# A change to a kernel

A Trainium2 kernel in raw Bass for eight cores. Each change is traced through the code before it is run; then its result is given, and at the end why.

## The inputs

From the reference program:

~~~python
D_MODEL = 1024
BATCH = 4
SEQ = 8192
DEPTH = 1
D_MIX = D_MODEL
D_POOL = D_MIX // 2
D_CONV = D_MIX - D_POOL
POOL_WINDOWS = (2, 4, 8, 16)
N_POOL_GROUPS = len(POOL_WINDOWS)
POOL_GROUP_W = D_POOL // N_POOL_GROUPS
CONV_WIDTH = 31
LN_EPS = 1e-5
DEEPNORM_ALPHA = (2.0 * DEPTH) ** 0.25
DEEPNORM_BETA = (8.0 * DEPTH) ** -0.25
IN_SPLITS = (D_POOL, D_POOL, 2 * D_CONV, D_CONV)
D_IN = sum(IN_SPLITS)
def setup_inputs(seed: int = 0) -> dict:
    key = jax.random.key(seed)
    ks = jax.random.split(key, 20)
    f32 = jnp.float32
    nrm = lambda k, shape, s: (jax.random.normal(k, shape, f32) * s)
    inputs = {
        "x": nrm(ks[0], (BATCH, SEQ, D_MODEL), 1.0),
        "c": nrm(ks[1], (BATCH, D_MODEL), 1.0),
        "w_ada": nrm(ks[2], (D_MODEL, 3 * D_MODEL), 0.5 * D_MODEL ** -0.5),
        "b_ada": nrm(ks[3], (3 * D_MODEL,), 0.01),
        "w_in": nrm(ks[4], (D_MODEL, D_IN), D_MODEL ** -0.5),
        "b_in": nrm(ks[5], (D_IN,), 0.01),
        "w_pool": nrm(ks[6], (N_POOL_GROUPS, POOL_GROUP_W, POOL_GROUP_W), DEEPNORM_BETA * POOL_GROUP_W ** -0.5),
        "b_pool": nrm(ks[7], (N_POOL_GROUPS, POOL_GROUP_W), 0.01),
        "ls_pool": 1.0 + nrm(ks[8], (D_POOL,), 0.02),
        "w_dw": nrm(ks[9], (CONV_WIDTH, 1, D_CONV), CONV_WIDTH ** -0.5),
        "b_dw": nrm(ks[10], (D_CONV,), 0.01),
        "ln_conv_g": 1.0 + nrm(ks[11], (D_CONV,), 0.02),
        "ln_conv_b": nrm(ks[12], (D_CONV,), 0.01),
        "w_pw": nrm(ks[13], (D_CONV, D_CONV), DEEPNORM_BETA * D_CONV ** -0.5),
        "b_pw": nrm(ks[14], (D_CONV,), 0.01),
        "w_out": nrm(ks[15], (D_MIX, D_MODEL), DEEPNORM_BETA * D_MIX ** -0.5),
        "b_out": nrm(ks[16], (D_MODEL,), 0.01),
        "ln_post_g": 1.0 + nrm(ks[17], (D_MODEL,), 0.02),
        "ln_post_b": nrm(ks[18], (D_MODEL,), 0.01),
    }
    return inputs
~~~

## The kernel

This version passes the check below. Parts that the changes do not touch are left out, as marked.

~~~python
import numpy as np
from contextlib import ExitStack
import concourse.bass as bass
import concourse.mybir as mybir
from concourse.bass_utils import run_bass_kernel_spmd
F32 = mybir.dt.float32
BF16 = mybir.dt.bfloat16
AF = mybir.ActivationFunctionType
ALU = mybir.AluOpType
AX = mybir.AxisListType
D = 1024
DIN = 2560
SEQ = 8192
NCORES = 8
TOK = 4096
TT = 512
NSUB = TT // 128
NT = TOK // TT
# ... lines 19 to 29 left out
EPS = 1e-5
POOLW = (2, 4, 8, 16)
C_C, C_BIN, C_BPOOL, C_LS, C_LNG, C_LNB, C_BPW, C_MASK, C_INVC, C_BADA, C_BDW = (
# ... lines 33 to 39 stand in the diff
    "d_win0", "d_win1", "d_win2", "d_win3", "d_win4", "d_wpool", "d_wpw", "d_gpb", "d_wout",
    "d_v8", "d_cn", "d_ht",
# ... lines 42 to 48 stand in the diff
)
def pf_groups():
    order = [("mod", 0, 0)]
    for k in range(NT):
        b = k - 1
        order += [("sig", k, j) for j in range(4)]
        if k == 0:
            order += [("sigh", 0, j) for j in range(4)]
        order += [("a", k, j) for j in range(4)]
        if k == 0:
            order += [("ah", 0, j) for j in range(4)]
# ... lines 60 to 79 stand in the diff
    return order
def freed_by(key):
    kind, k, i = key
    if kind in ("u", "za", "sig", "zb"):
        return kind, 4 * k + i + 1
    if kind in ("uh", "sigh", "gate"):
# ... lines 86 to 101 left out
def build_nc():
    nc = bass.Bass("TRN2", target_bir_lowering=False)
    def din(name, shape):
        return nc.dram_tensor(name, shape, F32, kind="ExternalInput").ap()
# ... lines 106 to 114 left out
    w_out = din("w_out", [D, D])
    y = nc.dram_tensor("y", [TOK, D], F32, kind="ExternalOutput").ap()
    with ExitStack() as es:
        def sb(name, shape, dt):
            return es.enter_context(nc.sbuf_tensor(name, shape, dt))
        def ps(name, shape, dt):
            return es.enter_context(nc.psum_tensor(name, shape, dt))
        S = {n: es.enter_context(nc.semaphore(n)) for n in SEMS}
        colt = sb("colt", [128, NCOL], F32)
        bprow = sb("bprow", [128, D], BF16)
        gpbt = sb("gpbt", [128, 2 * D], F32)
# ... lines 126 to 132 left out
        modcol = sb("modcol", [128, 16], F32)
        zcol = sb("zcol", [128, 16], BF16)
        bmask = sb("bmask", [128, 4], F32)
        win = sb("win", [128, 8, DIN], BF16)
        wout = sb("wout", [128, 8, D], BF16)
        wpw = sb("wpw", [128, 4, 512], BF16)
# ... lines 139 to 147 stand in the diff
        ubuf = sb("ubuf", [128, 4, W], F32)
        scr = [sb("scr%d" % i, [128, W], F32) for i in range(2)]
        vsrc = sb("vsrc", [128, NPH, 4, VW], BF16)
        v8 = sb("v8", [128, 8, 4, VW], BF16)
# ... lines 152 to 165 left out
        yb, ya, szb, sza, pooled, lnv, sig = [av(i) for i in range(7)]
        xnf = xn[:].rearrange("p a b -> p (a b)")
        ybl, yal = [xnf[:, i * 4 * TT:(i + 1) * 4 * TT].rearrange("p (a b) -> p a b", b=TT) for i in range(2)]
        def ybk(k):
# ... lines 170 to 175 stand in the diff
        hTh = pooled[:, 0, 0:8 * HL].rearrange("p (c t) -> p c t", t=HL)
        hsig = pooled[:, 1, 0:4 * HL].rearrange("p (c t) -> p c t", t=HL)
        xnh = pooled[0:HL].rearrange("p a b -> p (a b)")[:, D:2 * D]
        rep = yb.rearrange("p a b -> p (a b)")[:, 0:D].rearrange("p (c n) -> p c n", n=128)
        pF = [ps("pF%d" % i, [128, 512], F32) for i in range(8)]
        pT = [pF[6 + i][:].bitcast(BF16) for i in range(2)]
# ... lines 182 to 186 left out
        before = {}
# ... lines 188 to 190 left out
        def bank(kind, k, i):
            return pF[place[kind, k, i]]
        def col(c, n=1):
            return colt[:, c:c + n]
        def phases(ap):
            return ap.rearrange("p (t q) -> p q t", q=NPH)
        identf = scr[1][:, 0:128]
        blkf = scr[1][:, 128:256].rearrange("p (a b) -> p a b", b=NC16)
        repi = scr[1][:, 256:256 + NC16]
        wtabt = ubuf[:].rearrange("p a b -> p (a b)").bitcast(BF16)[:, 0:32 * ND * NPH]
# ... lines 201 to 215 stand in the diff
            i = n - 4 * (NT - 1)
            if i < 0:
                r = n % NF
# ... lines 219 to 224 left out
        def sp(e):
            def load_x(n):
                xt, _, _, _, _, _, sem, _, last = xslot(n)
                if last is not None:
                    e.wait_ge(S["xn"], last + 1)
                if n == 0:
                    e.dma_start(out=xt[0:HL, :], in_=x[0:HL, :]).then_inc(S[sem], 16)
                else:
                    r0 = HL + (n - 1) * 128
                    e.dma_start(out=xt, in_=x[r0:r0 + 128, :]).then_inc(S[sem], 16)
            def load_f(n):
                ft, _, _, _, _, _, sem, _, st, _ = fslot(n)
                i = n - 4 * (NT - 1)
                if i == 3:
                    e.wait_ge(S["pooled"], 4 * NT)
                elif i >= 0:
                    e.wait_ge(S["xn"], 4 * NT + 1)
                elif n >= NF:
                    e.wait_ge(S[st], 16 * (n // NF))
# ... lines 244 to 247 left out
            def store(n):
                ft, _, _, _, _, _, _, _, st, _ = fslot(n)
                i = n - 4 * (NT - 1)
                if i < 2:
                    e.wait_ge(S["aff"], n + 1)
                    e.dma_start(out=y[n * 128:(n + 1) * 128, :], in_=ft).then_inc(S[st], 16)
                else:
                    for h in range(2):
                        e.wait_ge(S["affd"], 2 * (i - 2) + h + 1)
                        e.dma_start(out=y[n * 128:(n + 1) * 128, h * 512:(h + 1) * 512],
                                    in_=ft[:, h * 512:(h + 1) * 512]).then_inc(S[st], 16)
            def to_phases(k):
# ... lines 260 to 262 left out
                else:
                    e.wait_ge(S["halov"], k)
                    e.wait_ge(S["cv"], 4 * k)
# ... lines 266 to 268 left out
            def transpose_x(k):
                e.wait_ge(S["ip"], 20 * k)
                e.wait_ge(S["xn"], 5 + 4 * k)
                for s in range(NSUB):
                    e.dma_start_transpose(out=hT[:, :, s * 128:(s + 1) * 128],
                                          in_=xn[:, s, :]).then_inc(S["d_ht"], 16)
            def to_channels(k):
                e.wait_ge(S["cnorm"], k + 1)
                for q in range(NPH):
                    e.dma_start(out=cnb[:, q].rearrange("p j t -> p (j t)"),
                                in_=cbf[NC16 * q:NC16 * (q + 1)].rearrange("p (g j) t -> p g (j t)", j=4)
                                ).then_inc(S["d_cn"], 16)
# ... lines 281 to 291 stand in the diff
                    store(4 * (b - 1) + 3)
                if b >= 0:
                    for s in range(4):
# ... lines 295 to 298 left out
                if k == NT - 1:
                    for s in range(3):
                        load_f(4 * k + s)
                if 0 < k < NT - 1:
# ... lines 303 to 308 stand in the diff
                    load_f(4 * k + 3)
                if b >= 0:
                    store(4 * b)
# ... lines 312 to 317 left out
            for r in range(NF):
                e.wait_ge(S["d_st%d" % r], 16 * (NT - 1))
            for r in range(4):
                e.wait_ge(S["d_stl%d" % r], 16 if r < 2 else 32)
        def pe(e):
            def take(kind, k, i):
                if before[kind, k, i] is not None:
                    sem, count = freed_by(before[kind, k, i])
                    e.wait_ge(S[sem], count)
                return bank(kind, k, i)
            def transposes(k, q):
                if q == 0:
                    e.wait_ge(S["xn"], 5 + 4 * k)
# ... lines 331 to 334 left out
                if q >= 2:
                    if k == 0:
                        e.wait_ge(S["htr"], 2 * (q - 1))
                    else:
                        e.wait_ge(S["ht"], 8 * (k - 1) + 2 * (q - 1))
                for c in (2 * q, 2 * q + 1):
                    for s in range(NSUB):
                        ins = e.transpose(
                            out=pT[q % 2][:, (c % 2) * 512 + s * 128:(c % 2) * 512 + (s + 1) * 128],
                            in_=xn[:, s, c * 128:(c + 1) * 128], identity=ident[:])
                ins.then_inc(S["tr"], 1)
            def in_proj(kind, k, i, m):
                if k == 0:
# ... lines 348 to 354 stand in the diff
                                   start=(kc == 0), stop=(kc == 7))
                ins.then_inc(S["ip"], 1)
            def in_proj_halo(kind, i, m):
                e.wait_ge(S["htm"], 16)
# ... lines 359 to 364 left out
            def conv(k, i):
                if i == 0:
                    e.wait_ge(S["d_v8"], 128 * (k + 1))
                if k == 0:
                    e.wait_ge(S["wconv"], 2 * i + 2)
# ... lines 370 to 376 left out
                ins.then_inc(S["cv"], 1)
            def stats(k):
                e.wait_ge(S["cvo"], 4 * k + 4)
                bk = take("st", k, 0)
                for gr in range(32):
                    e.matmul(bk[:, 0:NV], lhsT=blk[:], rhs=cbf[:, gr, :], start=(gr == 0), stop=(gr == 31))
                e.wait_ge(S["csq"], 4 * k + 4)
                for gr in range(32):
                    ins = e.matmul(bk[:, NV:2 * NV], lhsT=blk[:], rhs=csq[:, gr, :],
                                   start=(gr == 0), stop=(gr == 31))
                ins.then_inc(S["st"], 1)
# ... lines 388 to 403 left out
            def out_proj(b, i):
                s, h = i // 2, i % 2
                if i == 0:
                    e.wait_ge(S["yb"], 4 * b + 4)
                    e.wait_ge(S["ya"], 4 * b + 4)
                    if b == 0:
                        e.wait_ge(S["fold"], 8)
                        e.wait_ge(S["bprow"], 2)
                bk = take("op", b, i)
                for kc in range(8):
                    lhs = (yak(b)[:, kc, s * 128:(s + 1) * 128] if kc < 4
                           else ybk(b)[:, kc - 4, s * 128:(s + 1) * 128])
                    e.matmul(bk[:], lhsT=lhs, rhs=wout[:, kc, h * 512:(h + 1) * 512], start=(kc == 0), stop=False)
                e.matmul(bk[:], lhsT=onesbf[:], rhs=bprow[:, h * 512:(h + 1) * 512],
                         start=False, stop=True).then_inc(S["op"], 1)
            e.wait_ge(S["init"], 1)
            e.wait_ge(S["xn"], 1)
# ... lines 421 to 428 left out
            e.wait_ge(S["init"], 5)
            e.matmul(bk[:, 0:16], lhsT=ident[:], rhs=zcol[:], start=True, stop=False)
            for kc in range(8):
                e.wait_ge(S["d_wa%d" % kc], 16)
# ... lines 433 to 435 left out
            ins.then_inc(S["mod"], 1)
            for k in range(NT):
# ... lines 438 to 450 left out
                if k == 1:
                    e.wait_ge(S["rep"], 8)
                    e.wait_ge(S["d_wg"], 16)
                    for h in range(2):
                        bk = take("gate", 0, h)
                        for kc in range(8):
# ... lines 457 to 481 stand in the diff
                        stats(k)
                        for i in range(2, 8):
                            out_proj(b, i)
# ... lines 485 to 496 stand in the diff
                        group_linear(k, g)
                    out_proj(b, 6)
                    out_proj(b, 7)
                    for i in range(8):
                        out_proj(k, i)
        def act(e):
            def norm_x(n):
                xt, _, _, _, rs, nm, _, _, _ = xslot(n)
                np_ = HL if n == 0 else 128
                dst = xnh if n == 0 else xn[:, (n - 1) % 4, :]
                t = (n - 1) // 4
                if t == 1 or t == 2:
                    e.wait_ge(S["tr"], 4 * t)
                elif t > 2:
                    e.wait_ge(S["d_ht"], 64 * (t - 2))
                e.wait_ge(S["l_nm"], n + 1)
                e.activation(out=dst, in_=xt[0:np_, :], func=AF.Identity, bias=nm[0:np_, :],
                             scale=rs[0:np_, :]).then_inc(S["xn"], 1)
            def std_x(n):
                _, _, mv, ve_, _, _, _, _, _ = xslot(n)
                np_ = HL if n == 0 else 128
                e.wait_ge(S["l_mv"], n + 1)
                e.activation(out=ve_[0:np_, :], in_=mv[0:np_, 1:2], func=AF.Sqrt, bias=epst[0:np_, :],
                             scale=1.0).then_inc(S["l_ve"], 1)
            def h_out(k, c):
                e.wait_ge(S["tr"], 4 * k + c // 2 + 1)
                if c == 0:
                    e.wait_ge(S["ip"], 20 * k)
                e.activation(out=hT[:, c, :], in_=pT[(c // 2) % 2][:, (c % 2) * 512:(c % 2 + 1) * 512],
                             func=AF.Identity, bias=modcol[:, c:c + 1],
                             scale=modcol[:, 8 + c:9 + c]).then_inc(S["ht"], 1)
            def modulate(k):
                e.wait_ge(S["d_ht"], 64 * (k - 1))
                for c in range(8):
                    e.activation(out=hT[:, c, :], in_=hT[:, c, :], func=AF.Identity, bias=modcol[:, c:c + 1],
# ... lines 532 to 540 stand in the diff
                if k > 0:
                    e.wait_ge(S["halou"], k)
                e.activation(out=ubuf[:, j, HU:W], in_=bank("u", k, j)[:], func=AF.Identity, bias=col(C_BIN + j),
# ... lines 544 to 548 left out
            def za_out(k, j):
                e.wait_ge(S["ip"], 20 * k + 12 + j + 1)
                if k > 0:
                    e.wait_ge(S["ya"], 4 * (k - 1) + j + 1)
                e.activation(out=sza[:, j, :], in_=bank("za", k, j)[:], func=AF.Silu, bias=col(C_BIN + 4 + j),
                             scale=1.0).then_inc(S["za"], 1)
            def zb_out(k, j):
                e.wait_ge(S["ip"], 20 * k + 16 + j + 1)
                if k > 0:
                    e.wait_ge(S["yb"], 4 * (k - 1) + j + 1)
                e.activation(out=szb[:, j, :], in_=bank("zb", k, j)[:], func=AF.Silu, bias=col(C_BIN + 16 + j),
                             scale=1.0).then_inc(S["zb"], 1)
            def std_c(k):
                e.wait_ge(S["var"], k + 1)
                e.activation(out=ve[:], in_=ve[:], func=AF.Sqrt, bias=epst[:], scale=1.0).then_inc(S["std"], 1)
            def lnv_out(k, j):
                e.wait_ge(S["d_cn"], 128 * (k + 1))
                e.activation(out=lnv[:, j, :].rearrange("p (q t) -> p q t", q=NPH), in_=cnb[:, :, j, :],
                             func=AF.Silu, bias=col(C_LNB + j),
                             scale=col(C_LNG + j)).then_inc(S["lnv"], 1)
            def final(n):
                ft, _, _, _, rs, nm, _, _, _, _ = fslot(n)
                e.wait_ge(S["f_nm"], n + 1)
                e.activation(out=ft, in_=ft, func=AF.Identity, bias=nm, scale=rs).then_inc(S["fin"], 1)
            def std_f(i):
                _, _, mv, ve_, _, _, _, _, _, _ = fslot(4 * (NT - 1) + i)
                e.wait_ge(S["f_mv"], 4 * (NT - 1) + i + 1)
                e.activation(out=ve_, in_=mv[:, 1:2], func=AF.Sqrt, bias=epst[:], scale=1.0).then_inc(S["f_std"], 1)
            e.wait_ge(S["d_cols"], 16)
            e.activation(out=siluc[:], in_=col(C_C, 8), func=AF.Silu).then_inc(S["siluc"], 1)
            e.activation(out=siluc16[:], in_=col(C_C, 8), func=AF.Silu).then_inc(S["siluc"], 1)
            e.wait_ge(S["init"], 4)
# ... lines 581 to 594 left out
            for c in range(8):
                e.wait_ge(S["tr"], c // 2 + 1)
                e.activation(out=hT[:, c, :], in_=pT[(c // 2) % 2][:, (c % 2) * 512:(c % 2 + 1) * 512],
                             func=AF.Identity).then_inc(S["htr"], 1)
            for k in range(NT):
                b = k - 1
                nx = 1 + 4 * (k + 1)
                more = k + 1 < NT
# ... lines 603 to 608 left out
                if k == 0:
                    for j in range(4):
                        e.wait_ge(S["iph"], j + 1)
                        e.activation(out=hsig[:, j, :], in_=bank("sigh", 0, j)[:, 0:HL], func=AF.Sigmoid,
                                     bias=col(C_BIN + 12 + j), scale=1.0).then_inc(S["sigh"], 1)
                if b >= 1:
                    final(4 * (b - 1) + 3)
# ... lines 616 to 621 stand in the diff
                        e.wait_ge(S["iph"], 8 + m + 1)
                        e.activation(out=ubuf[:, m, 0:HU], in_=bank("uh", 0, m)[:, HL - HU:HL], func=AF.Identity,
                                     bias=bmask[:, m:m + 1], scale=col(C_MASK)).then_inc(S["uh"], 1)
                    norm_x(nx)
                u_out(k, 0)
                if more:
                    norm_x(nx + 1 if k == 0 else nx + 2)
                u_out(k, 1)
                u_out(k, 2)
# ... lines 631 to 670 stand in the diff
            final(4 * (b - 1) + 2)
            final(4 * (b - 1) + 3)
            std_f(0)
            final(4 * b)
# ... lines 675 to 678 left out
        def dve(e):
# ... lines 680 to 685 left out
            def stats_x(n):
                xt, st, mv, _, _, _, sem, cnt, last = xslot(n)
                np_ = HL if n == 0 else 128
                e.wait_ge(S[sem], cnt)
                e.bn_stats(out=st[0:np_, 0, :], in_=xt[0:np_, 0:512])
                chain(e.bn_stats(out=st[0:np_, 1, :], in_=xt[0:np_, 512:1024]))
                if last is not None:
                    e.wait_ge(S["xn"], last + 1)
                chained()
                e.bn_aggr(out=mv[0:np_, :], in_=st[0:np_].rearrange("p a b -> p (a b)")).then_inc(S["l_mv"], 1)
            def nm_x(n):
# ... lines 697 to 701 left out
                e.wait_ge(S["l_mv"], n + 1)
                e.tensor_scalar(out=nm[0:np_, :], in0=mv[0:np_, 0:1], scalar1=rs[0:np_, :], scalar2=-1.0,
                                op0=ALU.mult, op1=ALU.mult).then_inc(S["l_nm"], 1)
            def glu(k, j):
                e.wait_ge(S["ip"], 20 * k + 4 + j + 1)
                e.wait_ge(S["sig"], 4 * k + j + 1)
# ... lines 708 to 714 stand in the diff
                e.wait_ge(S["zb"], 4 * b + mo + 1)
                if 0 < b < NT - 1:
                    e.wait_ge(S["op"], 8 * b)
                e.scalar_tensor_tensor(out=ybk(b)[:, mo, :].rearrange("p (t q) -> p t q", q=NPH),
                                       in0=bank("pw", b, mo)[:].rearrange("p (q t) -> p t q", q=NPH),
                                       scalar=col(C_BPW + mo),
                                       in1=szb[:, mo, :].rearrange("p (t q) -> p t q", q=NPH),
                                       op0=ALU.add, op1=ALU.mult).then_inc(S["yb"], 1)
            def ya_out(k, g):
                e.wait_ge(S["gl"], 4 * k + g + 1)
# ... lines 725 to 730 stand in the diff
                e.wait_ge(S["cv"], 4 * k + i + 1)
                if k > 0:
                    e.wait_ge(S["pw"], 4 * k)
                e.tensor_tensor(out=cbf[:, 8 * i:8 * i + 8, :],
                                in0=bank("cv", k, i)[:].rearrange("p (g t) -> p g t", t=NV),
                                in1=colt[:, C_BDW + 8 * i:C_BDW + 8 * i + 8].unsqueeze(2).broadcast_to([128, 8, NV]),
                                op=ALU.add).then_inc(S["cvo"], 1)
            def pooled_out(k, g):
# ... lines 739 to 746 left out
                if k == 0:
# ... lines 748 to 751 left out
                    chain(e.tensor_tensor(out=tmph[:, 0:16], in0=sums[:, HU:HU + 16],
                                          in1=colt[:, C_INVC + 16 * g:C_INVC + 16 * g + 16], op=ALU.mult))
                    chained()
# ... lines 755 to 760 stand in the diff
                if k > 0:
                    e.wait_ge(S["cnorm"], k)
                chain(e.tensor_copy(out=meansb[:], in_=bk[:, 0:NV]))
# ... lines 764 to 773 left out
                e.tensor_tensor(out=cbf[:], in0=cbf[:],
                                in1=rstd[:].unsqueeze(1).broadcast_to([128, 32, NV]),
                                op=ALU.mult).then_inc(S["cnorm"], 1)
            def residual(b, i):
                n, h = 4 * b + i // 2, i % 2
                ft, st, mv, _, _, _, sem, cnt, _, last = fslot(n)
                half = ft[:, h * 512:(h + 1) * 512]
                e.wait_ge(S["op"], 8 * b + i + 1)
                e.wait_ge(S[sem], cnt)
                e.scalar_tensor_tensor(out=half, in0=half, scalar=ALPHA, in1=bank("op", b, i)[:],
                                       op0=ALU.mult, op1=ALU.add).then_inc(S["opev"], 1)
                e.wait_ge(S["opev"], 8 * b + i + 1)
                ins = e.bn_stats(out=st[:, h, :], in_=half)
                if h == 1:
                    chain(ins)
                    chained()
                    if last is not None:
                        e.wait_ge(S["fin"], last + 1)
                    e.bn_aggr(out=mv, in_=st.rearrange("p a b -> p (a b)")).then_inc(S["f_mv"], 1)
# ... lines 793 to 819 left out
                    e.tensor_tensor(out=gate[:, h * 512:(h + 1) * 512], in0=bank("gate", 0, h)[:],
                                    in1=gate[:, h * 512:(h + 1) * 512], op=ALU.add).then_inc(S["gate"], 1)
# ... lines 822 to 827 left out
            def fold(kc):
                if kc == 0:
                    e.wait_ge(S["d_wout"], 16 * 8)
                e.scalar_tensor_tensor(out=wout[:, kc, :], in0=wout[:, kc, :],
                                       scalar=col(C_LS + kc) if kc < 4 else 1.0,
                                       in1=gate, op0=ALU.mult, op1=ALU.mult).then_inc(S["fold"], 1)
            e.wait_ge(S["identf"], 4)
            e.tensor_copy(out=ident[:], in_=identf).then_inc(S["init"], 1)
# ... lines 836 to 839 left out
            e.tensor_copy(out=blk[:].rearrange("p (a b) -> p a b", b=NC16), in_=blkf).then_inc(S["init"], 1)
# ... lines 841 to 870 left out
            e.tensor_tensor(out=modcol[:], in0=bank("mod", 0, 0)[:, 0:16], in1=col(C_BADA, 16),
                            op=ALU.add).then_inc(S["modcol"], 1)
            e.wait_ge(S["modcol"], 1)
            e.tensor_scalar(out=modcol[:, 8:16], in0=modcol[:, 8:16], scalar1=1.0, scalar2=None,
                            op0=ALU.add).then_inc(S["modcol"], 1)
            e.wait_ge(S["modcol"], 2)
            e.wait_ge(S["htr"], 8)
            for c in range(8):
                e.tensor_scalar(out=hT[:, c, :], in0=hT[:, c, :], scalar1=modcol[:, 8 + c:9 + c],
                                scalar2=modcol[:, c:c + 1], op0=ALU.mult, op1=ALU.add).then_inc(S["htm"], 1)
            e.wait_ge(S["hth"], 8)
            for c in range(8):
                e.tensor_scalar(out=hTh[:, c, :], in0=hTh[:, c, :], scalar1=modcol[:, 8 + c:9 + c],
                                scalar2=modcol[:, c:c + 1], op0=ALU.mult, op1=ALU.add).then_inc(S["htm"], 1)
            e.wait_ge(S["siluc"], 1)
            e.wait_ge(S["init"], 6)
            for c in range(8):
                e.tensor_scalar(out=rep[:, c, :], in0=onesbf[:], scalar1=siluc[:, c:c + 1], scalar2=None,
                                op0=ALU.mult).then_inc(S["rep"], 1)
            conv_weights(6)
            conv_weights(7)
            for k in range(NT):
                b = k - 1
                nx = 1 + 4 * (k + 1)
                more = k + 1 < NT
# ... lines 896 to 902 left out
                if k == 0:
                    for j in range(4):
# ... lines 905 to 908 left out
                        chain(e.scalar_tensor_tensor(out=tmph[:], in0=bank("ah", 0, j)[:, 0:HL],
                                                     scalar=col(C_BIN + 8 + j), in1=hsig[:, j, :],
                                                     op0=ALU.add, op1=ALU.mult))
# ... lines 912 to 959 stand in the diff
                    for g in range(4):
                        ya_out(k, g)
                    residual(b, 6)
                    residual(b, 7)
                    residual(k, 0)
                    residual(k, 1)
                    residual(k, 2)
                    rs_last(0)
                    residual(k, 3)
                    residual(k, 4)
# ... lines 970 to 978 stand in the diff
                    last_plus_b(3)
        def pool(e):
# ... lines 981 to 986 left out
            def rs_x(n):
                _, _, mv, ve_, rs, nm, _, _, _ = xslot(n)
                e.wait_ge(S["l_mv"], n + 1)
                chain(e.tensor_scalar(out=ve_, in0=mv[:, 1:2], scalar1=EPS, scalar2=None, op0=ALU.add))
                chained()
                chain(e.tensor_tensor(out=rs, in0=ve_, in1=nhalf[:], op=ALU.pow))
                chained()
                e.tensor_scalar(out=nm, in0=mv[:, 0:1], scalar1=rs, scalar2=-1.0,
                                op0=ALU.mult, op1=ALU.mult).then_inc(S["l_nm"], 1)
            def rs_f(n):
                _, _, mv, ve_, rs, nm, _, _, _, _ = fslot(n)
                e.wait_ge(S["f_mv"], n + 1)
                chain(e.tensor_scalar(out=ve_, in0=mv[:, 1:2], scalar1=EPS, scalar2=None, op0=ALU.add))
                chained()
                e.tensor_tensor(out=rs, in0=ve_, in1=nhalf[:], op=ALU.pow).then_inc(S["f_rs"], 1)
                e.wait_ge(S["f_rs"], n + 1)
                e.tensor_scalar(out=nm, in0=mv[:, 0:1], scalar1=rs, scalar2=-1.0,
                                op0=ALU.mult, op1=ALU.mult).then_inc(S["f_nm"], 1)
# ... lines 1005 to 1031 left out
            def affine(n):
                ft = fslot(n)[0]
                if n == 0:
                    e.wait_ge(S["d_gpb"], 16)
                e.wait_ge(S["fin"], n + 1)
                chain(e.tensor_tensor(out=ft, in0=ft, in1=gpbt[:, 0:D], op=ALU.mult))
                chained()
                e.tensor_tensor(out=ft, in0=ft, in1=gpbt[:, D:2 * D], op=ALU.add).then_inc(S["aff"], 1)
            e.dma_start(out=wtabt, in_=wtab[:, :]).then_inc(S["d_wtab"], 16)
            for kc in range(8):
                e.dma_start(out=wa[kc], in_=w_ada[kc * 128:(kc + 1) * 128, 0:2048]).then_inc(S["d_wa%d" % kc], 16)
# ... lines 1043 to 1054 left out
            for g in (3, 2, 0, 1, 4):
                if g == 1:
                    for n in range(5, 8):
                        xt, _, _, _, _, _, sem, _, last = xslot(n)
                        e.wait_ge(S["xn"], last + 1)
# ... lines 1060 to 1063 left out
                            ).then_inc(S["d_win%d" % g], 16)
            e.dma_start(out=wpw[:], in_=w_pw.rearrange("(k p) n -> p k n", p=128)).then_inc(S["d_wpw"], 16)
            e.dma_start(out=wpool[:], in_=w_pool.rearrange("g c d -> c g d")).then_inc(S["d_wpool"], 16)
# ... lines 1067 to 1072 stand in the diff
                more = k + 1 < NT
                if b >= 1:
                    rs_f(4 * (b - 1) + 3)
                if more:
                    if k == 0:
                        e.wait_ge(S["init"], 4)
# ... lines 1079 to 1081 left out
                if more:
                    rs_x(nx + 1)
                if b >= 1:
                    affine(4 * (b - 1) + 3)
                if k == 0:
# ... lines 1087 to 1123 stand in the diff
        with nc.Block() as block:
            block.tensor(pe)
            block.scalar(act)
# ... lines 1127 to 1187 left out
~~~

## The check

Each version is built for the chip and then run in the instruction-level simulator with its race detector on. The run must end, and the outputs must be finite and agree with the reference within bounds. A version can fail by a data race, a semaphore race, a deadlock, NaN or inf, wrong values, a read of memory that it has not written, or a refusal by the build. The simulator fills memory that was never written with NaN and refuses most reads of bytes that still belong to an earlier tile.

## Change 1, to the kernel above

~~~diff
--- before.py
+++ after.py
@@ -33,7 +33,7 @@
     0, 8, 28, 32, 36, 40, 44, 48, 49, 113, 129)
 NCOL = 129 + 32
 SEMS = (
-    "d_cols", "d_brow", "d_bout", "d_xin0", "d_xin1", "d_xin2", "d_xf0", "d_xf1", "d_xs0", "d_xs1", "d_xs2",
+    "d_cols", "d_brow", "d_bout", "d_xin0", "d_xin1", "d_xin2", "d_xf0", "d_xf1", "d_x8", "d_xs0", "d_xs1", "d_xs2",
     "d_l0", "d_l1", "d_l2", "d_l3", "d_stl0", "d_stl1", "d_stl2", "d_stl3",
     "d_f0", "d_f1", "d_f2", "d_f3", "d_st0", "d_st1", "d_st2", "d_st3",
     "d_wtab", "d_wa0", "d_wa1", "d_wa2", "d_wa3", "d_wa4", "d_wa5", "d_wa6", "d_wa7", "d_wg",
@@ -42,7 +42,7 @@
     "trh", "tr", "mod", "gmod", "iph", "ip", "cv", "st", "pw", "gl", "op",
     "siluc", "l_ve", "xn", "hth", "htr", "ht", "uh", "u", "za", "sigh", "sig", "zb",
     "csq", "std", "lnv", "f_std", "fin",
-    "init", "bzero", "repi", "wconv", "bmask", "modcol", "rep", "gate", "bprow", "fold", "htm", "l_mv", "l_nm",
+    "init", "bzero", "repi", "wconv", "bmask", "modcol", "rep", "gate", "bprow", "fold", "htm", "htv", "l_mv", "l_nm",
     "pooled", "cvo", "var", "rstd", "cnorm", "vh", "v", "yb", "ya", "opev", "f_mv", "f_nm", "timesg", "affd",
     "dchain",
     "identf", "halou", "halov", "wsum", "f_rs", "aff", "pchain",
@@ -60,20 +60,24 @@
             order += [("uh", 0, j) for j in range(4)]
         if k == 1:
             order += [("gate", 0, 0), ("gate", 0, 1)]
+        if k == 1:
+            order += [("u", k, j) for j in range(4)]
         if k > 0:
             order += [("pw", b, j) for j in range(4)] + [("gl", b, j) for j in range(4)]
+        if k != 1:
+            order += [("u", k, j) for j in range(4)]
         if k < NT - 1:
-            order += [(kind, k, j) for kind in ("u", "za", "zb", "cv") for j in range(4)]
+            order += [(kind, k, j) for kind in ("za", "zb", "cv") for j in range(4)]
             if k > 0:
                 order += [("op", b, 0), ("op", b, 1)]
             order += [("st", k, 0)]
             if k > 0:
                 order += [("op", b, i) for i in range(2, 8)]
         else:
-            order += [(kind, k, j) for kind in ("u", "cv", "za") for j in range(4)]
-            order += [("st", k, 0)]
-            order += [("zb", k, j) for j in range(4)]
-            order += [("op", b, i) for i in range(6)]
+            order += [("cv", k, j) for j in range(4)]
+            order += [("op", b, 0), ("op", b, 1), ("st", k, 0)]
+            order += [(kind, k, j) for kind in ("za", "zb") for j in range(4)]
+            order += [("op", b, i) for i in range(2, 6)]
             order += [("pw", k, j) for j in range(4)] + [("gl", k, j) for j in range(4)]
             order += [("op", b, 6), ("op", b, 7)]
             order += [("op", k, i) for i in range(8)]
@@ -139,9 +143,9 @@
         wpool = sb("wpool", [128, 4, 128], BF16)
         wconv = sb("wconv", [128, 32, ND, 128], BF16)
         xin = [sb("xin%d" % i, [128, D], F32) for i in range(3)]
-        lstat = sb("lstat", [128, 3, 17], F32)
-        lst = [lstat[:, i, 0:12].rearrange("p (a b) -> p a b", b=6) for i in range(3)]
-        lmv, lve, lrs, lnm = [[lstat[:, i, c:c + n] for i in range(3)]
+        lstat = sb("lstat", [128, 4, 17], F32)
+        lst = [lstat[:, i, 0:12].rearrange("p (a b) -> p a b", b=6) for i in range(4)]
+        lmv, lve, lrs, lnm = [[lstat[:, i, c:c + n] for i in range(4)]
                               for c, n in ((12, 2), (14, 1), (15, 1), (16, 1))]
         xn = sb("xn", [128, NSUB, D], BF16)
         hT = sb("hT", [128, 8, TT], BF16)
@@ -170,6 +174,8 @@
             return yb if k < NT - 1 else ybl
         def yak(k):
             return ya if k < NT - 1 else yal
+        def sigk(k):
+            return ya if k == 1 else sig
         cbf = arena[:, 5, :].rearrange("p (g t) -> p g t", t=NV)
         csq = arena[:, 6, :].rearrange("p (g t) -> p g t", t=NV)
         cnb = arena[:, 6, :].rearrange("p (q j t) -> p q j t", q=NPH, j=4)
@@ -201,15 +207,18 @@
         wof = wout[:].rearrange("p a b -> p (a b)")
         wa = [wof[:, i * 2048:(i + 1) * 2048] for i in range(4)] + [arena[:, i, :] for i in range(4)]
         wg = fball[:].rearrange("p a b -> p (a b)").bitcast(BF16).rearrange("p (c n) -> p c n", n=D)
+        x8 = gpbt[:, D:2 * D]
         gate = gpbt[:, 0:D]
         boutst = gpbt[0:1, D:2 * D]
         def xslot(n):
             if n in (3, 4):
                 r = n - 3
                 return fbuf[r], fst[r], fmv[r], fve[r], frs[r], fnm[r], "d_xf%d" % r, 16, None
-            m = n if n < 3 else n - 2
+            if n == 8:
+                return x8, lst[3], lmv[3], lve[3], lrs[3], lnm[3], "d_x8", 16, None
+            m = n if n < 3 else n - 2 if n < 8 else n - 3
             r = m % 3
-            last = None if m < 3 else n - 5 if m < 6 else n - 3
+            last = None if m < 3 else n - 5 if m < 6 else n - 4 if m < 9 else n - 3
             sem, cnt = ("d_xs%d" % r, 16) if m // 3 == 1 else ("d_xin%d" % r, 16 * max(1, m // 3))
             return xin[r][:], lst[r], lmv[r], lve[r], lrs[r], lnm[r], sem, cnt, last
         def fslot(n):
@@ -281,11 +290,13 @@
             e.dma_start(out=colt[:], in_=cols[:, :]).then_inc(S["d_cols"], 16)
             for n in range(5):
                 load_x(n)
+            e.wait_ge(S["d_win3"], 16)
+            load_x(8)
             for k in range(NT):
                 b = k - 1
                 nx = 1 + 4 * (k + 1)
                 to_phases(k)
-                if k + 1 < NT:
+                if 0 < k < NT - 1:
                     load_x(nx + 3)
                 if b >= 1:
                     store(4 * (b - 1) + 2)
@@ -303,6 +314,7 @@
                     transpose_x(k + 1)
                 if k == 0:
                     e.dma_start(out=gate, in_=rows[0:1, :].broadcast_to([128, D])).then_inc(S["d_brow"], 16)
+                    e.wait_ge(S["xn"], 9)
                     e.dma_start(out=boutst, in_=rows[1:2, :]).then_inc(S["d_bout"], 16)
                 to_channels(k)
                 if k == NT - 1:
@@ -348,7 +360,8 @@
                     e.wait_ge(S["htm"], 8)
                     e.wait_ge(S["d_win%d" % (m // 4)], 16)
                 else:
-                    e.wait_ge(S["ht"], 8 * k)
+                    e.wait_ge(S["htv"], 2)
+                    e.wait_ge(S["ht"], 8 * k - 2)
                 bk = take(kind, k, i)
                 for kc in range(8):
                     ins = e.matmul(bk[:], lhsT=win[:, kc, m * 128:(m + 1) * 128], rhs=hT[:, kc, :],
@@ -457,25 +470,29 @@
                             ins = e.matmul(bk[:], lhsT=rep[:, kc, :], rhs=wg[:, kc, h * 512:(h + 1) * 512],
                                            start=(kc == 0), stop=(kc == 7))
                         ins.then_inc(S["gmod"], 1)
+                    for j in range(4):
+                        in_proj("u", k, j, j)
                 if k > 0:
                     pointwise(b)
                     for g in range(4):
                         group_linear(b, g)
-                for j in range(4):
-                    in_proj("u", k, j, j)
+                if k != 1:
+                    for j in range(4):
+                        in_proj("u", k, j, j)
                 if k < NT - 1:
                     for j in range(4):
                         in_proj("za", k, j, 4 + j)
+                    if k == 0:
+                        transposes(1, 0)
+                        transposes(1, 1)
                     for j in range(4):
                         in_proj("zb", k, j, 16 + j)
                     for i in range(4):
                         conv(k, i)
                     if k == 0:
-                        transposes(1, 0)
-                        transposes(1, 1)
-                        stats(k)
                         transposes(1, 2)
                         transposes(1, 3)
+                        stats(k)
                     else:
                         out_proj(b, 0)
                         out_proj(b, 1)
@@ -485,12 +502,14 @@
                 else:
                     for i in range(4):
                         conv(k, i)
+                    out_proj(b, 0)
+                    out_proj(b, 1)
+                    stats(k)
                     for j in range(4):
                         in_proj("za", k, j, 4 + j)
-                    stats(k)
                     for j in range(4):
                         in_proj("zb", k, j, 16 + j)
-                    for i in range(6):
+                    for i in range(2, 6):
                         out_proj(b, i)
                     pointwise(k)
                     for g in range(4):
@@ -532,9 +551,9 @@
                                  scale=modcol[:, 8 + c:9 + c]).then_inc(S["ht"], 1)
             def sig_out(k, j):
                 e.wait_ge(S["ip"], 20 * k + j + 1)
-                if k > 0:
+                if k > 1:
                     e.wait_ge(S["lnv"], 4 * k)
-                e.activation(out=sig[:, j, :], in_=bank("sig", k, j)[:], func=AF.Sigmoid, bias=col(C_BIN + 12 + j),
+                e.activation(out=sigk(k)[:, j, :], in_=bank("sig", k, j)[:], func=AF.Sigmoid, bias=col(C_BIN + 12 + j),
                              scale=1.0).then_inc(S["sig"], 1)
             def u_out(k, j):
                 e.wait_ge(S["ip"], 20 * k + 8 + j + 1)
@@ -616,6 +635,9 @@
                 if more and k > 0:
                     norm_x(nx)
                     norm_x(nx + 1)
+                if k == 1:
+                    for j in range(4):
+                        lnv_out(b, j)
                 if k == 0:
                     e.wait_ge(S["bmask"], 1)
                     for m in range(4):
@@ -631,40 +653,42 @@
                 u_out(k, 3)
                 if k == 0:
                     norm_x(nx + 2)
+                    norm_x(nx + 3)
                 if more:
                     za_out(k, 0)
                     za_out(k, 1)
-                    norm_x(nx + 3)
+                    if k > 0:
+                        norm_x(nx + 3)
                     za_out(k, 2)
                     za_out(k, 3)
                     for j in range(4):
                         zb_out(k, j)
+                    if k == 0:
+                        for c in range(4):
+                            h_out(k + 1, c)
                     for i in range(4):
                         square(k, i)
                     if k == 0:
-                        for c in range(4):
-                            h_out(k + 1, c)
+                        h_out(k + 1, 4)
+                        h_out(k + 1, 5)
                         std_c(k)
-                        for c in range(4, 8):
-                            h_out(k + 1, c)
                     else:
                         modulate(k + 1)
                         std_c(k)
                         final(4 * b)
-                    for j in range(4):
-                        lnv_out(k, j)
+                        for j in range(4):
+                            lnv_out(k, j)
                 else:
                     for i in range(4):
                         square(k, i)
+                    std_c(k)
+                    final(4 * b)
                     for j in range(4):
                         za_out(k, j)
-                    zb_out(k, 0)
-                    std_c(k)
-                    for j in range(1, 4):
+                    for j in range(4):
                         zb_out(k, j)
                     for j in range(4):
                         lnv_out(k, j)
-                    final(4 * b)
                 if b >= 0:
                     final(4 * b + 1)
             b = NT - 1
@@ -708,7 +732,7 @@
                 if k > 0:
                     e.wait_ge(S["halov"], k)
                 e.scalar_tensor_tensor(out=vsrc[:, :, j, NH:VW], in0=phases(bank("a", k, j)[:]),
-                                       scalar=col(C_BIN + 8 + j), in1=phases(sig[:, j, :]),
+                                       scalar=col(C_BIN + 8 + j), in1=phases(sigk(k)[:, j, :]),
                                        op0=ALU.add, op1=ALU.mult).then_inc(S["v"], 1)
             def yb_out(b, mo):
                 e.wait_ge(S["pw"], 4 * b + mo + 1)
@@ -725,6 +749,8 @@
                 e.wait_ge(S["za"], 4 * k + g + 1)
                 if 0 < k < NT - 1:
                     e.wait_ge(S["op"], 8 * k)
+                if k == 0:
+                    e.wait_ge(S["v"], 8)
                 e.scalar_tensor_tensor(out=yak(k)[:, g, :], in0=bank("gl", k, g)[:], scalar=col(C_BPOOL + g),
                                        in1=sza[:, g, :], op0=ALU.add, op1=ALU.mult).then_inc(S["ya"], 1)
             def conv_out(k, i):
@@ -755,6 +781,12 @@
                     ins = e.tensor_tensor(out=pooled[:, g, 0:16], in0=tmph[:, 0:16],
                                           in1=ubuf[:, g, HU:HU + 16], op=ALU.subtract)
                 ins.then_inc(S["pooled"], 1)
+            def h_out(c):
+                e.wait_ge(S["tr"], 4 + c // 2 + 1)
+                e.wait_ge(S["ip"], 20)
+                e.tensor_scalar(out=hT[:, c, :], in0=pT[(c // 2) % 2][:, (c % 2) * 512:(c % 2 + 1) * 512],
+                                scalar1=modcol[:, 8 + c:9 + c], scalar2=modcol[:, c:c + 1],
+                                op0=ALU.mult, op1=ALU.add).then_inc(S["htv"], 1)
             def conv_norm(k):
                 bk = bank("st", k, 0)
                 e.wait_ge(S["st"], k + 1)
@@ -912,48 +944,62 @@
                         chained()
                         e.tensor_scalar(out=vsrc[:, :, j, 0:NH], in0=phases(tmph[:]), scalar1=col(C_MASK),
                                         scalar2=None, op0=ALU.mult).then_inc(S["vh"], 1)
-                    stats_x(nx)
-                    stats_x(nx + 1)
+                    for n in range(nx, nx + 4):
+                        stats_x(n)
+                    pooled_out(k, 0)
+                    pooled_out(k, 1)
+                    pooled_out(k, 2)
+                    conv_out(k, 0)
+                    conv_out(k, 1)
+                    pooled_out(k, 3)
+                    conv_out(k, 2)
+                    conv_out(k, 3)
+                    h_out(6)
+                    h_out(7)
+                    conv_norm(k)
+                    continue
                 if k == 1:
                     gate_row()
-                if b >= 0:
-                    for mo in range(4):
-                        yb_out(b, mo)
-                    for g in range(4):
-                        ya_out(b, g)
+                for mo in range(4):
+                    yb_out(b, mo)
+                for g in range(4):
+                    ya_out(b, g)
                 if more:
                     stats_x(nx + 2)
-                    if k > 0:
-                        stats_x(nx + 3)
-                pooled_out(k, 0)
-                pooled_out(k, 1)
-                if k == 0:
+                    if k == 1:
+                        for kc in range(4):
+                            fold(kc)
                     stats_x(nx + 3)
-                if k == 1:
-                    for kc in range(4):
-                        fold(kc)
-                pooled_out(k, 2)
-                if k == 1:
-                    for kc in range(4, 8):
-                        fold(kc)
-                if not more:
-                    for i in range(4):
-                        conv_out(k, i)
-                pooled_out(k, 3)
-                if more:
-                    for i in range(4):
-                        conv_out(k, i)
-                    if k > 0:
-                        residual(b, 0)
-                        residual(b, 1)
-                conv_norm(k)
-                if k == 0:
-                    continue
-                if more:
+                    pooled_out(k, 0)
+                    if k == 1:
+                        fold(4)
+                        fold(5)
+                    pooled_out(k, 1)
+                    if k == 1:
+                        fold(6)
+                        fold(7)
+                    conv_out(k, 0)
+                    conv_out(k, 1)
+                    pooled_out(k, 2)
+                    conv_out(k, 2)
+                    conv_out(k, 3)
+                    residual(b, 0)
+                    pooled_out(k, 3)
+                    residual(b, 1)
+                    conv_norm(k)
                     for i in range(2, 8):
                         residual(b, i)
                 else:
-                    for i in range(6):
+                    for i in range(4):
+                        conv_out(k, i)
+                    residual(b, 0)
+                    residual(b, 1)
+                    pooled_out(k, 0)
+                    conv_norm(k)
+                    pooled_out(k, 1)
+                    pooled_out(k, 2)
+                    pooled_out(k, 3)
+                    for i in range(2, 6):
                         residual(b, i)
                     for mo in range(4):
                         yb_out(k, mo)
@@ -970,9 +1016,9 @@
                     rs_last(1)
                     residual(k, 5)
                     last_times_g(2)
-                    residual(k, 6)
                     rs_last(2)
                     last_plus_b(2)
+                    residual(k, 6)
                     residual(k, 7)
                     last_times_g(3)
                     rs_last(3)
@@ -1067,6 +1113,9 @@
             e.wait_ge(S["xn"], 5)
             e.dma_start(out=wg, in_=w_ada[:, 2048:3072].rearrange("(k p) n -> p k n", p=128)
                         ).then_inc(S["d_wg"], 16)
+            e.wait_ge(S["mod"], 1)
+            for kc in range(8):
+                e.dma_start(out=wout[:, kc, :], in_=w_out[kc * 128:(kc + 1) * 128, :]).then_inc(S["d_wout"], 16)
             for k in range(NT):
                 b = k - 1
                 nx = 1 + 4 * (k + 1)
@@ -1087,37 +1136,36 @@
                     e.wait_ge(S["uh"], 4)
                     e.wait_ge(S["wconv"], 8)
                     rs_x(nx + 2)
+                    rs_x(nx + 3)
                 window_sums(k, 0)
                 if more and k > 0:
                     rs_x(nx + 2)
                     rs_x(nx + 3)
                 window_sums(k, 1)
+                if not more:
+                    rs_f(4 * b)
+                    affine(4 * b)
                 window_sums(k, 2)
-                if k == 0:
-                    rs_x(nx + 3)
                 window_sums(k, 3)
                 if more:
                     halo_u(k + 1)
                     halo_v(k + 1)
-                if k == 0:
-                    e.wait_ge(S["mod"], 1)
-                    e.wait_ge(S["d_cn"], 128)
-                    for kc in range(8):
-                        e.dma_start(out=wout[:, kc, :],
-                                    in_=w_out[kc * 128:(kc + 1) * 128, :]).then_inc(S["d_wout"], 16)
                 if k == 1:
                     e.wait_ge(S["fold"], 8)
                     e.wait_ge(S["bprow"], 2)
                     e.dma_start(out=gpbt[:], in_=gpb[:, :]).then_inc(S["d_gpb"], 16)
-                if b >= 0:
+                if b >= 0 and more:
                     rs_f(4 * b)
                     rs_f(4 * b + 1)
                     affine(4 * b)
                     rs_f(4 * b + 2)
                     affine(4 * b + 1)
             b = NT - 1
+            rs_f(4 * (b - 1) + 1)
+            affine(4 * (b - 1) + 1)
+            rs_f(4 * (b - 1) + 2)
+            affine(4 * (b - 1) + 2)
             rs_f(4 * (b - 1) + 3)
-            affine(4 * (b - 1) + 2)
             affine(4 * (b - 1) + 3)
             affine(4 * b)
             affine(4 * b + 1)
~~~

### Trace

1. Hunks in diff order.
   - New semaphores `d_x8` and `htv`.
   - `pf_groups` reorders "u" at k=1 and reorders the tail of k=7.
   - `lstat` gains a fourth slot (+68 bytes per partition).
   - `sigk(1)` becomes `ya`. `x8` lies on `gpbt[:, D:2*D]`, and `xslot` is renumbered.
   - SP loads x tile 8 early and waits for `xn` 9 before `boutst`.
   - PE has a new `in_proj` wait, moves "u", moves the transposes and reorders k=7.
   - ACT moves `lnv_out(0)` into k=1, splits `h_out` and moves `std_c`/`final`.
   - DVE gets `h_out`, new loop bodies and a new tail order.
   - Pool loads `wout` early, moves `rs_x`, `rs_f` and `affine`.

2. PSUM order against PE order.
   - k=1 PE issues sig, a, gate, u, pw, gl, za, zb, cv, op0-1, st, op2-7, as the list does.
   - k=7 PE issues u, cv, op0-1, st, za, zb, op2-5, pw, gl, op6-7, which also matches.
   - `ip` stays in the order sig, a, u, za, zb within each k, so `20*k + 8 + j + 1` and the like still name the right group.
   - The placement lines are left out; `take` waits on the bank's previous owner.

3. `xslot`.
   - n=9 gives m=6, slot 0. Its previous user is m=3, n=5, and `last = n-4 = 5`. n=10 and 11 give 6 and 7.
   - n=12 gives m=9, slot 0, last 9, which is right.
   - `d_xin0` has 16 from n=0. n=5 counts on `d_xs0`, so n=9 brings 32, equal to `16 * (m//3)`.
   - n=8 has its own slot, semaphore and statistics.

4. Are the bytes of `x8` reused too soon?
   - `boutst` now follows `e.wait_ge(S["xn"], 9)`. Increment 9 is `norm_x(8)`, which needs `l_nm` 9, hence `l_mv` 9, hence both `bn_stats` reads.
   - The gate row goes to the other half. The later `gpbt` load waits for `fold` 8 and `bprow` 2.
   - Early users of that half in left-out lines cannot be checked.

5. Can the wait for `d_win3` stall the start?
   - Group 3 is the first in `(3, 2, 0, 1, 4)`, and the visible wait on `xn` comes only at g=1. DVE's `stats_x(8)` therefore gets its data without needing itself.

6. k=0, tracing the new waits.
   - DVE runs `stats_x` 5 to 8 (tiles 5 to 7 wait `xn` 1 to 3). Pool then does `rs_x(7)` and `rs_x(8)` after `uh` 4 and `wconv` 8, both produced before them.
   - ACT does `norm_x(5)` to `norm_x(8)` around `u_out` 0-3; these need tr ≥ 4 and, by `l_nm`, Pool's `rs_x`.
   - PE's `transposes(1,0)` wants `xn` 9, reached before zb. ACT's `h_out(1,0..3)` follows `zb_out` and wants ip 20 and tr 5, 6; PE has issued both.
   - `transposes(1,2)` wants ht 2, and `transposes(1,3)` wants ht 4. Those four come before the squares on ACT, so there is no circle through `cvo`.
   - DVE's `h_out(6)` wants tr 8 and then frees itself. `stats` wants the csq increments, whose squares are already ahead of `h_out(1,4)` on ACT.

7. Does the split of `hT` lose an order?
   - ACT adds 6 to `ht`. With eight from each later `modulate`, the total for k is 8k-2, exactly the new threshold, with `htv` 2.
   - DVE's h_out waits `ip` 20 before overwriting hT.
   - Chunks 6 and 7 are in `pT[1]`, while ACT's 4 and 5 are in `pT[0]`, so these are different banks. The Trainium skill's PSUM page makes any two engines on one bank and quadrant at once an error. Chunks 2 and 3 of `pT[1]` finish before transpose 3 through ht 4.
   - PE's k=1 groups start only after ht 6 and htv 2, so banks 6 and 7 are empty then.
   - A bf16 PSUM read with fp32 `[P,1]` scalars and an SBUF output is legal for VectorE.
   - Whether k=0 groups occupy banks 6 or 7 when `transposes(1,0)` moves before zb depends on left-out lines.

8. `ya` as the sig buffer at k=1.
   - Earlier it held `wa[5]`, read by the mod matmuls. `sig_out(1)` waits ip 21, later on PE.
   - `ya_out(0)` overwrites it after `v` 8, meaning all four `glu(1,j)` have read it. `out_proj(0)` reads it only after `ya` 4.
   - `glu` at k=1 must precede `ya_out` on DVE; its call is left out, but gate and u on PE come after a.

9. Late `lnv_out(0)`: does removing the lnv wait at k=1 expose `arena[6]`?
   - `sig_out(1)` no longer writes there. The next writer is `square(1,i)` into csq.
   - It consumes `conv_out(1,i)`, which has `e.wait_ge(S["pw"], 4 * k)`. Pointwise(0) consumes lnv, so the reads of cnb finished.
   - The same `pw` wait protects lnv (cbf) from `conv_out(1)`.
   - `sig_out(2)` returns to `sig` with lnv ≥ 8.
   - Circle? PE's u at k=1 does not need lnv. ACT then does lnv_out before u_out, pointwise follows, and the gl banks taken from u are freed by u_out. It resolves.

10. Early `wout` load. The dropped wait was `d_cn` 128; `mod` 1 stays, and it covers `wa[0..3]`, which is what shares those bytes. `mod` needs no Pool work from the loop.

11. k=1 and a middle trip.
    - `stats_x(12)` waits for its load, which waits `xn` 10, met by `norm_x(9)` before lnv_out on ACT.
    - Folds 0-7 come before any residual, so `out_proj(0,0)`'s fold 8 can be met. Of PE's work, `residual(b,0)` and `(b,1)` wait only on out_proj issued before stats.
    - pooled writes still follow `ya_out(b)`, hence the gl reads.

12. k=7.
    - ACT: squares, `std_c`, `final(24)`, za. `final(24)` needs Pool's `rs_f(24)` after `window_sums(7,1)`.
    - That needs f_mv 25 from `residual(6,1)`, which DVE does before `pooled_out(7,0)` and `conv_norm`. Its matmuls precede stats on PE.
    - Pool's `affine(24)` needs `fin` 25, which needs var from conv_norm. Before conv_norm DVE needs only group 0's sums.
    - Window sums 2 and 3 then serve pooled 2 and 3. No circle is found.

13. Semaphore order at the end.
    - Pool issues f_nm for 25, 26 and 27 with affines between. Could DVE's `rs_last(0)` increment first? ACT's `std_f(0)` stands after `final(27)`, which waits f_nm 28; the body of rs_last is left out, but it consumes that square root.
    - `rs_last(2)` before `residual(7,6)` needs f_mv 31, given by `residual(7,5)`. `last_plus_b(2)` already preceded `residual(7,7)`, so no new dependence on std_f(3) arises.

14. Weighing. No fault follows from the printed lines. The riskiest new accesses are the sig writes into `ya`, closed by `e.wait_ge(S["v"], 8)`, and the split evacuation, closed by `htv` 2 with ht 8k-2. What remains open is bank placement around the earlier transposes and unseen users of `gpbt`. The forecast is that the check should pass.

Verdict before the run: it passes the check (chance of passing: 77 in 100).

### Result

The version deadlocked.

~~~text
DeadlockException: Deadlock detected!
simulate(): machine quiescent with 5 timeline(s) still parked — deadlock:
  Core 0: PE waits for ACT, ACT waits for PL, PL waits for DVE, DVE waits for PE.
  Core 0: PE is stuck at I-1027 (EventSemaphore, just before kernel.py:416): u (Sem168) is 5 and must be >= 6. ACT I-5121 (Activation, kernel.py:562) would add 1, but comes 4 instructions after I-5117, where ACT is stuck; 26 more instructions would add to it.
  Core 0: ACT is stuck at I-5117 (EventSemaphore, just before kernel.py:532): l_nm (Sem191) is 11 and must be >= 12. PL I-7331 (TensorScalarPtr, kernel.py:1040) would add 1, but comes 5 instructions after I-7326, where PL is stuck; 21 more instructions would add to it.
  Core 0: PL is stuck at I-7326 (EventSemaphore, just before kernel.py:1036): l_mv (Sem190) is 11 and must be >= 12. DVE I-6043 (BNStatsAggregate, kernel.py:719) would add 1, but comes 17 instructions after I-6026, where DVE is stuck; 21 more instructions would add to it.
  Core 0: DVE is stuck at I-6026 (EventSemaphore, just before kernel.py:754): gl (Sem159) is 1 and must be >= 2. PE I-1028 (Matmult, kernel.py:416) would add 1, but comes 1 instruction after I-1027, where PE is stuck; 30 more instructions would add to it.
  Core 0: SP is stuck at I-8000 (EventSemaphore, just before kernel.py:243): xn (Sem163) is 11 and must be >= 12. ACT I-5118 (Activation, kernel.py:532) would add 1, but comes 1 instruction after I-5117, where ACT is stuck; 21 more instructions would add to it.
~~~

## Trying a fix

PE's `group_linear(0, 1)` waits for `u` 6 because `take` reuses the bank of u(1,1). ACT has done `u_out(1, 0)`, hence `u` 5, and stands in `norm_x(11)` (nx is 9) for `l_nm` 12. Pool's `rs_x(11)` waits for `l_mv` 12, which DVE's `stats_x(11)` gives only after all four `ya_out(0, g)`. DVE is at `ya_out(0, 1)`, waiting for `gl` 2. Change 1 put the k=1 u groups ahead of pw and gl in `pf_groups` and PE, but left `norm_x(nx + 2)` between `u_out(1, 0)` and `u_out(1, 1)`. A repair must free all u banks before that norm. Delaying it on ACT keeps DVE's order; hoisting `stats_x` would also serve. For later k, gl precedes u; the k=1 `norm_x(nx + 3)` already follows every `u_out`.

~~~diff
--- before.py
+++ after.py
@@ -647,11 +647,12 @@
                     norm_x(nx)
                 u_out(k, 0)
-                if more:
+                if more and k != 1:
                     norm_x(nx + 1 if k == 0 else nx + 2)
                 u_out(k, 1)
                 u_out(k, 2)
                 u_out(k, 3)
+                if k < 2:
+                    norm_x(nx + 2)
                 if k == 0:
-                    norm_x(nx + 2)
                     norm_x(nx + 3)
                 if more:
~~~

At k=1 ACT now finishes `u_out` 0 to 3, so `u` reaches 8, all gl groups run and DVE passes `ya_out` to `stats_x(11)`. Pool's `rs_x(11)` then releases `norm_x(11)`. The norms stay in tile order, so every `xn` count keeps its meaning, and no space is added. SP's wait for `xn` 12 is met later without a circle. The main risk is a second fault hidden so far in k=1 or the reordered k=7, where bank placement rests on left-out lines. Chance of passing: 77 in 100.

The patched version passed the check.

The run confirms that the cycle is gone and that the simulator finds no second fault; the patched version was not run on a chip. The patch cures the fault and keeps the early u groups, giving up `norm_x(11)` between the k=1 evacuations. "A repair must free all u banks before that norm" is too strong: hoisting `stats_x(11)` above the `ya_out` loop, which the try itself names, would leave the norm in place.

## Why change 1 failed

The rule that decides the case comes from the code's own waits: an engine's queue is served in order, so an evacuation that frees a PSUM bank must not stand behind a wait that needs the bank's next group. Before the change, "pw" and "gl" came ahead of "u" at k=1 and did not wait on `u_out(1, j)`, so the norm could stand between the evacuations.

A chip would hang too: the Trainium skill's architecture page gives each engine its own instruction stream, synchronized only by semaphores, and its debugging page lists unsatisfiable waits as a cause of hangs.

The trace in hindsight. Step 9 went wrong. It asked the right question and answered "the gl banks taken from u are freed by u_out. It resolves." It took the four u_outs to run back to back on ACT, where the printed code has a `norm_x` call after `u_out(k, 0)`. Following the inputs of that call through Pool to DVE would have led to the `ya_out` loop.

Step 11 came close: it traced `stats_x(12)` and its load, but not `stats_x(11)`, the first one after `ya_out`. Step 14's "No fault follows from the printed lines" is therefore too strong: the lines that fill `before` are left out, but step 9 itself granted that "gl" takes banks from "u", and, given that, `freed_by`, `take` and the printed loop bodies close the cycle. The deciding counts of steps 4, 7 and 13, `xn` 9, `ht` 8k-2 and `f_mv` 31, hold.

To carry over. When a reorder makes one matmul group inherit PSUM banks from another, follow every instruction that stands ahead of or between the evacuations freeing those banks, and check that none waits, through other engines, on the group that needs the banks.
